# A change to a kernel

A Trainium2 kernel in Tile. Each change is traced through the code before it is run; then its result is given, and at the end why.

## The inputs

From the reference program:

~~~python
D_MODEL = 1024
BATCH = 1
SEQ = 1024
DEPTH = 2
DEC_BATCH = 8
DEC_SEQ = 1
PAST_LEN = 8192
PAGE_SIZE = 128
N_EVEN = (DEPTH + 1) // 2
N_ODD = DEPTH // 2
GLA_HEADS = 4
GLA_DK = D_MODEL // 2 // GLA_HEADS
GLA_DV = D_MODEL // GLA_HEADS
GLA_QK_WIDTH = GLA_HEADS * GLA_DK
GLA_V_WIDTH = GLA_HEADS * GLA_DV
GATE_RANK = 16
GATE_TEMP = 16.0
GLA_CHUNK = 64
SCONV_WIDTH = D_MODEL
SCONV_K = 3
CCONV_WIDTH = D_MODEL
CCONV_K = 31
RMS_EPS = 1e-6
LN_EPS = 1e-5
EVEN_SPLITS = (GLA_QK_WIDTH, GLA_QK_WIDTH, GLA_V_WIDTH, GLA_V_WIDTH, GATE_RANK,
               SCONV_WIDTH, SCONV_WIDTH, SCONV_WIDTH, SCONV_WIDTH)
EVEN_PROJ = sum(EVEN_SPLITS)
EVEN_MIX_WIDTH = GLA_V_WIDTH + SCONV_WIDTH
kernel_name = 'hybrid_gla_shortconv_conformer_decode_step'
_first_inputs = setup_inputs
_narrow_inputs = setup_inputs
~~~

The reference program's inputs, by name, type and shape:

~~~text
x_prompt: float32 [1, 1024, 1024]
x_sample: float32 [8, 1, 1024]
state_gla: float32 [1, 8, 4, 128, 256]
state_sconv: float32 [1, 8, 2, 1024]
state_cconv: float32 [1, 8, 30, 1024]
norm_g: float32 [2, 1024]
w_in_a: float32 [1, 1024, 7184]
w_gate_up: float32 [1, 16, 512]
b_gate_up: float32 [1, 512]
gla_norm_g: float32 [1, 256]
w_sconv: float32 [1, 3, 1024]
w_out_a: float32 [1, 2048, 1024]
w_in_c: float32 [1, 1024, 3072]
b_in_c: float32 [1, 3072]
w_dwconv: float32 [1, 31, 1024]
b_dwconv: float32 [1, 1024]
ln_g: float32 [1, 1024]
ln_b: float32 [1, 1024]
w_out_c: float32 [1, 1024, 1024]
b_out_c: float32 [1, 1024]
final_norm_g: float32 [1024]
~~~

## The kernel

This version passes the check below.

~~~python
from contextlib import ExitStack
import concourse.bass as bass
import concourse.tile as tile
from concourse import mybir
from concourse._compat import with_exitstack
F32 = mybir.dt.float32
F32R = mybir.dt.float32r
I32 = mybir.dt.int32
AF = mybir.ActivationFunctionType
ALU = mybir.AluOpType
PSUM = bass.MemoryType.PSUM
DRAM = bass.MemoryType.DRAM
P = 128
NP = 1024
ND = 8
NT = NP + ND
CH = [(0, 384), (384, 384), (768, 264)]
KT = 8
H = 4
DV = 256
RANK = 16
VW = DV + RANK
PAD = 30
QS = 128.0 ** -0.5
EPS = 1e-6
LEPS = 1e-5
PAR = {}
_o = 0
for _n, _w in (("g0", 8), ("g1", 8), ("bgu", 4), ("gn", 2), ("wsc", 24), ("bic", 24), ("wdw", 248), ("bdw", 8),
               ("lng", 8), ("lnb", 8), ("boc", 8), ("fg", 8), ("eps", 4)):
    PAR[_n] = _o
    _o += _w
NPAR = _o
POOL_TILES = (0, 3, 6)
LN_AT = 5
LN_WAIT = (2, 6, 9)
@with_exitstack
def hybrid_step(ctx, tc, xT, wv, wa, wup, woa, wic, woc, par, ident_d, mask_d, smask_d, sgla, ssc, scc,
                y_o, glap_o, scp_o, ccp_o, glas_o, scs_o, ccs_o):
    nc = tc.nc
    pe, act, dve, pool, sp = nc.tensor, nc.scalar, nc.vector, nc.gpsimd, nc.sync
    ctx.enter_context(tc.manual_schedule(engines={mybir.EngineType.PE}))
    const = ctx.enter_context(tc.tile_pool(name="const", bufs=1))
    abig = ctx.enter_context(tc.tile_pool(name="abig", bufs=1))
    wp = ctx.enter_context(tc.tile_pool(name="wp", bufs=3))
    ring = ctx.enter_context(tc.tile_pool(name="ring", bufs=25))
    mmp = ctx.enter_context(tc.tile_pool(name="mmp", bufs=4, space=PSUM))
    gp = ctx.enter_context(tc.tile_pool(name="gp", bufs=4, space=PSUM))
    dram = ctx.enter_context(tc.tile_pool(name="dram", bufs=1, space=DRAM))
    cnt = [0]
    def nm(s):
        cnt[0] += 1
        return f"{s}{cnt[0]}"
    def T(shape, dt=F32, s="t"):
        return ring.tile(shape, dt, tag="t", name=nm(s))
    def mm_t():
        return mmp.tile([P, 512], F32, tag="mm", name=nm("mm"))
    def g_t():
        return gp.tile([P, 512], F32, tag="g", name=nm("g"))
    prm = const.tile([P, NPAR], F32, tag="prm", name="prm")
    ident = const.tile([P, P], F32, tag="ident", name="ident")
    mask = const.tile([P, P], I32, tag="mask", name="mask")
    misc = const.tile([P, 512], F32, tag="misc", name="misc")
    wup_t = misc[0:RANK, :]
    ones = const.tile([P, P], F32, tag="ones", name="ones")
    scp_t = const.tile([P, KT, 2], F32, tag="scp", name="scp_t")
    al = const.tile([P, 9, RANK], F32, tag="al", name="al")
    def pcol(n, i):
        return prm[:, PAR[n] + i:PAR[n] + i + 1]
    o_d = dram.tile([KT, P, NT], F32, tag="o_d", name="o_d")
    x1_d = dram.tile([KT, P, NT], F32, tag="x1_d", name="x1_d")
    dec_d = dram.tile([H, 3, ND, P], F32, tag="dec_d", name="dec_d")
    jobs = []
    def tick():
        for job in list(jobs):
            if job[1] > 0:
                job[1] -= 1
                continue
            try:
                job[1] = next(job[0]) or 0
            except StopIteration:
                jobs.remove(job)
    def start(gen, wait=0):
        jobs.append([gen, wait])
    def finish():
        while jobs:
            tick()
    def flat(src):
        return src.rearrange("p k c -> p (k c)")
    plan = []
    def plan_w(key, src, e, where=wp):
        plan.append((key, flat(src), src.shape[1] * src.shape[2], e, where))
    def plan_v(h, where=wp):
        for j in range(2):
            plan_w(("v", h, j), wv[h][:, j * 4:(j + 1) * 4, :], pool, where)
    def plan_a(i):
        plan_w(("a", i), wa[i], pool)
    plan_v(0)
    plan_v(1, ring)
    for h in range(H):
        plan_a(4 + h)
        plan_a(h)
        plan_a(8 + 2 * h)
        plan_a(9 + 2 * h)
        if h + 2 < H:
            plan_v(h + 2)
    for i in range(KT):
        for j in (32, 16, 40, 24):
            plan_a(j + i)
    for f in range(KT):
        for j in (1, 0):
            plan_w(("o", f, j), woa[f, j], pool)
    for i in range(KT):
        for j in (8, 0):
            plan_w(("c", j + i), wic[j + i], dve)
    for i in range(KT):
        plan_w(("c", 16 + i), wic[16 + i], dve)
    for f in range(KT):
        plan_w(("f", f), woc[f], pool)
    raws, parts, used = [], [], [0]
    def load_ahead(i):
        while len(raws) < min(i, len(plan)):
            _, src, n, _, _ = plan[len(raws)]
            raw = wp.tile([P, 1088], F32, tag="raw", name=nm("wr"), bufs=2)
            sp.dma_start(out=raw[:, :n], in_=src)
            raws.append(raw)
    def split_ahead(i):
        while len(parts) < min(i, len(plan)):
            load_ahead(len(parts) + 2)
            _, _, n, e, where = plan[len(parts)]
            raw = raws[len(parts)]
            if where is ring:
                h, l = T([P, n], F32R, s="wh"), T([P, n], F32R, s="wl")
            else:
                h = wp.tile([P, 1088], F32R, tag="wh", name=nm("wh"))
                l = wp.tile([P, 1088], F32R, tag="wl", name=nm("wl"))
            act.activation(h[:, :n], raw[:, :n], AF.Copy)
            e.tensor_tensor(out=l[:, :n], in0=raw[:, :n], in1=h[:, :n].bitcast(F32), op=ALU.subtract)
            parts.append((h, l))
    def W(*key, ahead=2):
        i = used[0]
        assert plan[i][0] == key, (plan[i][0], key)
        used[0] += 1
        split_ahead(i + 1 + ahead)
        return parts[i]
    def new_a(s):
        return [abig.tile([P, 2 * KT, n], F32R, tag=f"A{c}", name=nm(s)) for c, (_, n) in enumerate(CH)]
    def unit(c, terms, mid=None):
        ps = mm_t()
        out = ps[:, :CH[c][1]]
        tot = len(terms) * 3
        i = 0
        for wh, wl, xh, xl in terms:
            for w, x in ((wh, xh), (wh, xl), (wl, xh)):
                pe.matmul(out, w, x, start=(i == 0), stop=(i == tot - 1))
                i += 1
                if mid and i == mid[0]:
                    mid[1]()
        return out
    def a_terms(w, a, c):
        h, l = w
        return [(h[:, k * P:(k + 1) * P], l[:, k * P:(k + 1) * P], a[c][:, k, :], a[c][:, KT + k, :])
                for k in range(KT)]
    def units(w, a):
        for c in range(3):
            yield c, slice(CH[c][0], CH[c][0] + CH[c][1]), unit(c, a_terms(w, a, c))
            tick()
    sp.dma_start(out=prm, in_=par)
    xk = [T([P, NT], s="x") for _ in range(KT)]
    A = new_a("A")
    def split_x(c):
        lo, n = CH[c]
        for k in range(KT):
            act.activation(A[c][:, k, :], xk[k][:, lo:lo + n], AF.Copy, scale=pcol("g0", k))
            dve.scalar_tensor_tensor(out=A[c][:, KT + k, :], in0=xk[k][:, lo:lo + n], scalar=pcol("g0", k),
                                     in1=A[c][:, k, :].bitcast(F32), op0=ALU.mult, op1=ALU.subtract)
    def load_x(c):
        lo, n = CH[c]
        for k in range(KT):
            sp.dma_start(out=xk[k][:, lo:lo + n], in_=xT[:, k, lo:lo + n])
    load_ahead(1)
    load_x(0)
    split_ahead(1)
    split_x(0)
    split_ahead(2)
    load_x(1)
    load_x(2)
    split_x(1)
    split_x(2)
    sp.dma_start(out=ident, in_=ident_d)
    sp.dma_start(out=wup_t, in_=wup)
    sp.dma_start(out=mask, in_=mask_d)
    pool.memset(ones, 1.0)
    smask = T([P, NT], s="smask")
    sp.dma_start(out=smask, in_=smask_d)
    scT = T([P, 2, 512], s="scT")
    pool.memset(scT, 0.0)
    alT = T([RANK, NT], s="alT")
    rs = T([P, NT], s="rs")
    rs2 = T([P, NT], s="rs2")
    def v_proj(h):
        w, width = [W("v", h, j, ahead=2 - j) for j in range(2)], VW if h == 0 else DV
        V = [T([P, 4, DV], s="V") for _ in range(2)]
        for t in range(9):
            ps = mm_t()
            c = min(t // 3, 2)
            lo = (t * P if t < 8 else NT - P) - CH[c][0]
            i = 0
            for k in range(KT):
                wh, wl = w[k // 4]
                ks = slice((k % 4) * width, (k % 4 + 1) * width)
                xh = A[c][:, k, lo:lo + P]
                xl = A[c][:, KT + k, lo:lo + P]
                for x, m in ((xh, wh), (xh, wl), (xl, wh)):
                    pe.matmul(ps[:, :width], x, m[:, ks], start=(i == 0), stop=(i == 23))
                    i += 1
            if t < 8:
                dve.tensor_copy(V[t // 4][:, t % 4, :], ps[:, :DV])
            else:
                vd = T([P, DV], s="vd")
                dve.tensor_copy(vd, ps[:, :DV])
            if h == 0:
                act.activation(al[:, t, :], ps[:, DV:VW], AF.Copy)
            tick()
        start(v_dec(h, vd))
        return V
    vT = {}
    def v_dec(h, vd):
        ps = g_t()
        vT[h] = const.tile([P, 2, ND], F32, tag="vT", name=nm("vT"), bufs=3)
        for hf in range(2):
            pe.transpose(ps[:, hf * P:(hf + 1) * P], vd[:, hf * P:(hf + 1) * P], ident)
        act.activation(vT[h], ps[:, 0:DV].rearrange("p (a t) -> p a t", a=2)[:, :, P - ND:], AF.Copy)
        yield
    def rstd_chain(ps, out, inv_n, eps_i):
        act.activation(out, ps, AF.Ln, bias=pcol("eps", eps_i), scale=inv_n)
        act.activation(ps, ps, AF.Identity, bias=pcol("eps", 2 + eps_i), scale=-0.5 * inv_n)
        act.activation(out, out, AF.Exp, scale=-0.5)
        dve.tensor_tensor(out=ps, in0=ps, in1=out, op=ALU.mult)
        dve.tensor_tensor(out=ps, in0=ps, in1=out, op=ALU.mult)
        dve.scalar_tensor_tensor(out=out, in0=ps, scalar=1.5, in1=out, op0=ALU.add, op1=ALU.mult)
    def colsum(terms, c):
        lo, n = CH[c]
        ps = g_t()
        for i, t in enumerate(terms):
            pe.matmul(ps[:, :n], ones, t, start=(i == 0), stop=(i == len(terms) - 1))
        return ps[:, :n]
    def input_rms():
        ss = [T([P, NT], s="ss") for _ in range(2)]
        for j, e in ((0, dve), (1, pool)):
            act.activation(ss[j], xk[j], AF.Square)
            for k in range(j + 2, KT, 2):
                sq = T([P, NT], s="sq")
                act.activation(sq, xk[k], AF.Square)
                e.tensor_tensor(out=ss[j], in0=ss[j], in1=sq, op=ALU.add)
        dve.tensor_tensor(out=ss[0], in0=ss[0], in1=ss[1], op=ALU.add)
        yield 6
        for c, (lo, n) in enumerate(CH):
            rstd_chain(colsum([ss[0][:, lo:lo + n]], c), rs[:, lo:lo + n], 1.0 / 1024, 0)
        act.activation(rs2, rs, AF.Square)
        yield 1
        for grp in range(3):
            ps = g_t()
            for j in range(3):
                t = grp * 3 + j
                pe.transpose(ps[:RANK, j * P:(j + 1) * P], al[:, t, :], ident)
            n, lo = (384, grp * 384) if grp < 2 else (256, 768)
            dve.tensor_tensor(out=alT[:, lo:lo + n], in0=ps[:RANK, :n], in1=rs[:RANK, lo:lo + n], op=ALU.mult)
            if grp == 2:
                dve.tensor_tensor(out=alT[:, NP:NT], in0=ps[:RANK, 3 * P - ND:3 * P], in1=rs[:RANK, NP:NT], op=ALU.mult)
    G = {}
    def gates(h):
        la = T([P, NT], s="la")
        tm = T([P, NT], s="tm")
        for lo, n in CH:
            ps = g_t()
            pe.matmul(ps[:, :n], wup_t[:, h * P:(h + 1) * P], alT[:, lo:lo + n], start=True, stop=True)
            act.activation(tm[:, lo:lo + n], ps[:, :n], AF.Abs, bias=pcol("bgu", h))
            dve.tensor_scalar(out=la[:, lo:lo + n], in0=ps[:, :n], scalar1=pcol("bgu", h), scalar2=0.0,
                              op0=ALU.add, op1=ALU.min)
        act.activation(tm, tm, AF.Exp, scale=-1.0)
        act.activation(tm, tm, AF.Ln, bias=1.0)
        dve.tensor_tensor(out=la, in0=la, in1=tm, op=ALU.subtract)
        b = tm
        dve.tensor_tensor_scan(out=b, data0=smask, data1=la, initial=0.0, op0=ALU.mult, op1=ALU.add)
        E1 = T([P, NT], s="E1")
        act.activation(E1, b, AF.Exp, scale=1.0 / 16)
        bv = b[:, :NP].rearrange("p (c l) -> p c l", l=64)
        E3 = la
        dve.tensor_tensor(out=E3[:, :NP].rearrange("p (c l) -> p c l", l=64),
                          in0=bv[:, :, 63:64].to_broadcast([P, 16, 64]), in1=bv, op=ALU.subtract)
        pool.memset(E3[:, NP:], 0.0)
        E2 = b
        act.activation(E2, b, AF.Exp, scale=-1.0 / 16)
        act.activation(E3, E3, AF.Exp, scale=1.0 / 16)
        sm = const.tile([P, 32], F32, tag="sm", name=nm("sm"), bufs=2)
        dve.tensor_copy(sm[:, 0:16], E1[:, :NP].rearrange("p (c l) -> p c l", l=64)[:, :, 63])
        dve.tensor_copy(sm[:, 16:24], E1[:, NP:])
        smp = sm[:, 0:16].rearrange("p (c t) -> p c t", t=2)
        dve.tensor_tensor(out=sm[:, 24:32], in0=smp[:, :, 0], in1=smp[:, :, 1], op=ALU.mult)
        pool.memset(E1[:, NP:], 1.0)
        pool.tensor_tensor(out=E2, in0=E2, in1=rs2, op=ALU.mult)
        pool.tensor_tensor(out=E3, in0=E3, in1=rs2, op=ALU.mult)
        pool.tensor_tensor(out=E1, in0=E1, in1=rs, op=ALU.mult)
        G[h] = E1, E2, E3, sm
        yield
    def kq_proj(h):
        qe, ke, kd, sm = G[h]
        for c, s, ps in units(W("a", 4 + h), A):
            dve.tensor_tensor(out=ke[:, s], in0=ps, in1=ke[:, s], op=ALU.mult)
            dve.tensor_tensor(out=kd[:, s], in0=ps, in1=kd[:, s], op=ALU.mult)
        for c, s, ps in units(W("a", h), A):
            dve.scalar_tensor_tensor(out=qe[:, s], in0=ps, scalar=QS, in1=qe[:, s], op0=ALU.mult, op1=ALU.mult)
    SG = {}
    def gla(h, V):
        qe, ke, kd, sm = G[h]
        dq = const.tile([P, 3, ND], F32, tag="dq", name=nm("dq"), bufs=2)
        dve.tensor_copy(dq[:, 0, :], qe[:, NP:])
        dve.tensor_copy(dq[:, 1, :], kd[:, NP:])
        dve.tensor_copy(dq[:, 2, :], sm[:, 16:24])
        for Q in range(2):
            c0 = Q * 512
            ps = g_t()
            for j in range(4):
                lo = c0 + j * P
                pe.matmul(ps[:, j * P:(j + 1) * P], ke[:, lo:lo + P], qe[:, lo:lo + P], start=True, stop=True)
                pe.matmul(ps[0:64, j * P + 64:(j + 1) * P], kd[:, lo:lo + 64], qe[:, lo + 64:lo + P],
                          start=True, stop=True)
            dve.copy_predicated(scT[:, Q, :].rearrange("p (a b) -> p a b", a=4),
                                mask.unsqueeze(1).to_broadcast([P, 4, P]), ps.rearrange("p (a b) -> p a b", a=4))
            for tl, half, src in ((kd, 0, 1), (qe, 1, 0)):
                v = tl[:, c0:c0 + 512].rearrange("p (c t l) -> p c t l", t=2, l=64)[:, :, half, :]
                d = sm[:, Q * 8:Q * 8 + 8].rearrange("p (c t) -> p c t", t=2)[:, :, src:src + 1]
                pool.tensor_tensor(out=v, in0=v, in1=d.to_broadcast([P, 4, 64]), op=ALU.mult)
        yield
        kt = T([P, KT, P], s="kt")
        for Q in range(2):
            ps = g_t()
            for j in range(4):
                lo = Q * 512 + j * P
                pe.transpose(ps[:, j * P:(j + 1) * P], kd[:, lo:lo + P], ident)
            act.activation(kt[:, Q * 4:Q * 4 + 4, :].rearrange("p a b -> p (a b)"), ps, AF.Copy)
        ps = g_t()
        pe.transpose(ps[:3 * ND, :P], dq.rearrange("p a b -> p (a b)"), ident)
        dqT = T([3 * ND, P], s="dqT")
        act.activation(dqT, ps[:3 * ND, :P], AF.Copy)
        sp.dma_start(out=dec_d[h].rearrange("j b d -> (j b) d"), in_=dqT)
        bc = []
        for j in (2, 1, 0):
            t = T([P, ND, P], s="bc")
            sp.dma_start(out=t, in_=dec_d[h, j].partition_broadcast(P))
            bc.append(t)
        abc, kbc, qbc = bc
        s0 = [T([P, ND, P], s="s0") for _ in range(2)]
        for hf in range(2):
            sp.dma_start(out=s0[hf], in_=sgla[h, hf])
        yield
        S = [T([P, 4, DV], s="S") for _ in range(2)]
        sv = lambda i: S[i // 4][:, i % 4, :]
        for Q in range(2):
            for jj in range(2):
                ps = g_t()
                for j in range(2):
                    p_ = Q * 4 + jj * 2 + j
                    pe.matmul(ps[:, j * DV:(j + 1) * DV], kt[:, p_, :], V[Q][:, p_ % 4, :], start=True, stop=True)
                for j in range(2):
                    p_ = Q * 4 + jj * 2 + j
                    if p_ == 0:
                        dve.tensor_copy(sv(0), ps[:, :DV])
                    else:
                        dve.scalar_tensor_tensor(out=sv(p_), in0=sv(p_ - 1), scalar=sm[:, 24 + p_:25 + p_],
                                                 in1=ps[:, j * DV:(j + 1) * DV], op0=ALU.mult, op1=ALU.add)
            yield
        sp.dma_start(out=glap_o[h], in_=sv(7))
        o = [T([P, NT], s="o") for _ in range(2)]
        for Q in range(2):
            for hf in range(2):
                ps = g_t()
                hs = slice(hf * P, (hf + 1) * P)
                for j in range(4):
                    p_ = Q * 4 + j
                    lo = Q * 512 + j * P
                    pe.matmul(ps[:, j * P:(j + 1) * P], V[Q][:, j, hs], scT[:, Q, j * P:(j + 1) * P],
                              start=True, stop=(p_ == 0))
                    if p_ > 0:
                        pe.matmul(ps[:, j * P:(j + 1) * P], sv(p_ - 1)[:, hs], qe[:, lo:lo + P], start=False, stop=True)
                act.activation(o[hf][:, Q * 512:(Q + 1) * 512], ps, AF.Copy)
            hf = Q
            pool.tensor_tensor(out=s0[hf], in0=s0[hf], in1=abc, op=ALU.mult)
            for b in range(ND):
                dve.scalar_tensor_tensor(out=s0[hf][:, b, :], in0=kbc[:, b, :], scalar=vT[h][:, hf, b:b + 1],
                                         in1=s0[hf][:, b, :], op0=ALU.mult, op1=ALU.add)
            sp.dma_start(out=glas_o[h, hf], in_=s0[hf])
            if hf == 0:
                yield
        yield
        pr = kbc
        for hf in range(2):
            pool.tensor_tensor(out=pr, in0=s0[hf], in1=qbc, op=ALU.mult)
            dve.tensor_reduce(out=o[hf][:, NP:], in_=pr, axis=mybir.AxisListType.X, op=ALU.add)
        sq = T([P, NT], s="osq")
        rso = T([P, NT], s="rso")
        act.activation(sq, o[0], AF.Square)
        act.activation(rso, o[1], AF.Square)
        dve.tensor_tensor(out=sq, in0=sq, in1=rso, op=ALU.add)
        yield 3
        for c, (lo, n) in enumerate(CH):
            rstd_chain(colsum([sq[:, lo:lo + n]], c), rso[:, lo:lo + n], 1.0 / DV, 0)
        for hf in range(2):
            dve.scalar_tensor_tensor(out=o[hf], in0=o[hf], scalar=pcol("gn", hf), in1=rso, op0=ALU.mult, op1=ALU.mult)
            pool.tensor_tensor(out=o[hf], in0=o[hf], in1=SG[h, hf], op=ALU.mult)
            sp.dma_start(out=o_d[2 * h + hf], in_=o[hf])
    def g_proj(h):
        for hf in range(2):
            sg = T([P, NT], s="sg")
            for c, s, ps in units(W("a", 8 + 2 * h + hf), A):
                dve.tensor_tensor(out=sg[:, s], in0=ps, in1=rs[:, s], op=ALU.mult)
            act.activation(sg, sg, AF.Silu)
            SG[h, hf] = sg
    start(input_rms())
    Vs = [v_proj(0)]
    start(gates(0), 2)
    Vs.append(v_proj(1))
    for h in range(H):
        kq_proj(h)
        start(gla(h, Vs[h]))
        if h + 1 < H:
            start(gates(h + 1), 6 if h + 2 < H else 1)
        g_proj(h)
        if h + 2 < H:
            Vs.append(v_proj(h + 2))
    sscs = const.tile([P, KT, 2, ND], F32, tag="ident", name="sscs")
    scs_t = const.tile([P, KT, 2, ND], F32, tag="mask", name="scs_t")
    sp.dma_start(out=sscs, in_=ssc)
    cupd = const.tile([P, 2, KT, ND], F32, tag="al", name="cupd")
    cu_t, pd = cupd[:, 0], cupd[:, 1]
    late = const.tile([P, 512], F32, tag="misc", name="late")
    cf = late[:, 0:KT * 32].rearrange("p (k r j) -> p k r j", k=KT, r=2)
    ccp_t = late[:, KT * 32:KT * (32 + PAD)].rearrange("p (k j) -> p k j", k=KT)
    def conv_state():
        for j in range(2):
            st = T([P, 4, PAD, ND], s="cst")
            pr = T([P, 4, PAD, ND], s="cpr")
            sp.dma_start(out=st, in_=scc[:, j * 4:j * 4 + 4])
            sp.dma_start(out=ccs_o[:, j * 4:j * 4 + 4, 0:PAD - 1, :], in_=st[:, :, 1:PAD, :])
            yield 1
            for i in range(4):
                w = prm[:, PAR["wdw"] + (j * 4 + i) * 31:PAR["wdw"] + (j * 4 + i) * 31 + PAD]
                pool.tensor_tensor(out=pr[:, i], in0=st[:, i], in1=w.unsqueeze(2).to_broadcast([P, PAD, ND]), op=ALU.mult)
                dve.tensor_reduce(out=pd[:, j * 4 + i, :], in_=pr[:, i].rearrange("p j b -> p b j"),
                                  axis=mybir.AxisListType.X, op=ALU.add)
                yield
        bdw = prm[:, PAR["bdw"]:PAR["bdw"] + KT]
        dve.tensor_tensor(out=pd, in0=pd, in1=bdw.unsqueeze(2).to_broadcast([P, KT, ND]), op=ALU.add)
        wd = prm[:, PAR["wdw"]:PAR["wdw"] + KT * 31].rearrange("p (k j) -> p k j", j=31)
        ev, od = wd[:, :, 0:31:2], wd[:, :, 1:30:2]
        dve.tensor_tensor(out=cf[:, :, 0, 0:15], in0=od, in1=ev[:, :, 0:15], op=ALU.subtract)
        dve.tensor_scalar(out=cf[:, :, 0, 15:16], in0=ev[:, :, 15:16], scalar1=-1.0, scalar2=None, op0=ALU.mult)
        dve.tensor_tensor(out=cf[:, :, 1, 1:16], in0=od, in1=ev[:, :, 1:16], op=ALU.subtract)
        dve.tensor_scalar(out=cf[:, :, 1, 0:1], in0=ev[:, :, 0:1], scalar1=-1.0, scalar2=None, op0=ALU.mult)
    start(conv_state(), 20)
    Bm = []
    for i in range(KT):
        cs = T([P, NT], s="cs")
        for c, s, ps in units(W("a", 32 + i), A):
            dve.tensor_tensor(out=cs[:, s], in0=ps, in1=rs2[:, s], op=ALU.mult)
        ch = T([P, 2 + NT], s="ch")
        pool.memset(ch[:, 0:2], 0.0)
        for c, s, ps in units(W("a", 16 + i), A):
            dve.tensor_tensor(out=ch[:, s.start + 2:s.stop + 2], in0=ps, in1=cs[:, s], op=ALU.mult)
        w3 = [pcol("wsc", i * 3 + j) for j in range(3)]
        y = cs
        act.activation(y[:, :NP], ch[:, 0:NP], AF.Copy, scale=w3[0])
        for j in (1, 2):
            dve.scalar_tensor_tensor(out=y[:, :NP], in0=ch[:, j:j + NP], scalar=w3[j], in1=y[:, :NP],
                                     op0=ALU.mult, op1=ALU.add)
        act.activation(y[:, NP:], sscs[:, i, 0, :], AF.Copy, scale=w3[0])
        dve.scalar_tensor_tensor(out=y[:, NP:], in0=sscs[:, i, 1, :], scalar=w3[1], in1=y[:, NP:],
                                 op0=ALU.mult, op1=ALU.add)
        dve.scalar_tensor_tensor(out=y[:, NP:], in0=ch[:, NP + 2:], scalar=w3[2], in1=y[:, NP:],
                                 op0=ALU.mult, op1=ALU.add)
        pool.tensor_copy(scp_t[:, i, :], ch[:, NP:NP + 2])
        pool.tensor_copy(scs_t[:, i, 0, :], sscs[:, i, 1, :])
        pool.tensor_copy(scs_t[:, i, 1, :], ch[:, NP + 2:])
        zs = T([P, NT], s="zs")
        for c, s, ps in units(W("a", 40 + i), A):
            dve.tensor_tensor(out=zs[:, s], in0=ps, in1=rs[:, s], op=ALU.mult)
        act.activation(zs, zs, AF.Silu)
        pool.tensor_tensor(out=y, in0=y, in1=rs, op=ALU.mult)
        pool.tensor_tensor(out=y, in0=y, in1=zs, op=ALU.mult)
        bh = T([P, NT], F32R, s="bh")
        bl = T([P, NT], F32R, s="bl")
        for c, s, ps in units(W("a", 24 + i), A):
            dve.tensor_tensor(out=y[:, s], in0=ps, in1=y[:, s], op=ALU.mult)
            act.activation(bh[:, s], y[:, s], AF.Copy)
            dve.tensor_tensor(out=bl[:, s], in0=y[:, s], in1=bh[:, s].bitcast(F32), op=ALU.subtract)
        Bm.append((bh, bl))
    sp.dma_start(out=scp_o, in_=scp_t)
    sp.dma_start(out=scs_o, in_=scs_t)
    finish()
    O = new_a("O")
    for c, (lo, n) in enumerate(CH):
        for j in range(4):
            t = T([P, 2, 384], s="ol")
            sp.dma_start(out=t[:, :, :n], in_=o_d[2 * j:2 * j + 2, :, lo:lo + n].rearrange("k p n -> p k n"))
            act.activation(O[c][:, 2 * j:2 * j + 2, :], t[:, :, :n], AF.Copy)
            dve.tensor_tensor(out=O[c][:, KT + 2 * j:KT + 2 * j + 2, :], in0=t[:, :, :n],
                              in1=O[c][:, 2 * j:2 * j + 2, :].bitcast(F32), op=ALU.subtract)
    x1 = []
    ss1 = T([P, NT], s="ss1")
    X = []
    def x1_stat(c):
        lo, n = CH[c]
        rstd_chain(colsum([ss1[:, lo:lo + n]], c), ss1[:, lo:lo + n], 1.0 / 1024, 0)
    def x1_norm(c):
        lo, n = CH[c]
        s = slice(lo, lo + n)
        for k in range(KT):
            dve.scalar_tensor_tensor(out=x1[k][:, s], in0=x1[k][:, s], scalar=pcol("g1", k), in1=ss1[:, s],
                                     op0=ALU.mult, op1=ALU.mult)
            act.activation(X[c][:, k, :], x1[k][:, s], AF.Copy)
            dve.tensor_tensor(out=X[c][:, KT + k, :], in0=x1[k][:, s], in1=X[c][:, k, :].bitcast(F32),
                              op=ALU.subtract)
    for f in range(KT):
        wy = W("o", f, 1)
        wo = W("o", f, 0)
        xt = T([P, NT], s="x1")
        sp.dma_start(out=xt, in_=xT[:, f, :])
        x1.append(xt)
        last = f == KT - 1
        for c, (lo, n) in enumerate(CH):
            s = slice(lo, lo + n)
            terms = [(wy[0][:, k * P:(k + 1) * P], wy[1][:, k * P:(k + 1) * P], Bm[k][0][:, s], Bm[k][1][:, s])
                     for k in range(KT)] + a_terms(wo, O, c)
            ps = unit(c, terms, (20, lambda c=c: x1_stat(c - 1)) if last and c else None)
            dve.tensor_tensor(out=xt[:, s], in0=ps, in1=xt[:, s], op=ALU.add)
            if f == 0:
                act.activation(ss1[:, s], xt[:, s], AF.Square)
            else:
                sq = g_t()
                act.activation(sq[:, :n], xt[:, s], AF.Square)
                dve.tensor_tensor(out=ss1[:, s], in0=sq[:, :n], in1=ss1[:, s], op=ALU.add)
            if last:
                sp.dma_start(out=x1_d[f][:, s], in_=xt[:, s])
                if c == 1:
                    X = new_a("X")
                    x1_norm(0)
                elif c == 2:
                    x1_norm(1)
        if not last:
            sp.dma_start(out=x1_d[f], in_=xt)
    tt = [None] * KT
    bg = {"dve": [], "pool": []}
    def taps(i):
        wd = prm[:, PAR["wdw"] + i * 31:PAR["wdw"] + (i + 1) * 31]
        return lambda j: wd[:, 2 * j:2 * j + 1], lambda r, j: cf[:, i, r, j:j + 1]
    def conv_dve(i, u):
        ev, df = taps(i)
        t = T([P, 1039], s="us")
        us, cm = t[:, 0:527], t[:, 527:1039]
        dve.tensor_tensor(out=us, in0=u[:, 0, 0:527], in1=u[:, 1, 0:527], op=ALU.add)
        yield 0.6
        acc = [g_t() for _ in range(3)]
        act.activation(acc[0], us[:, 0:512], AF.Identity, scale=ev(0), bias=pcol("bdw", i))
        act.activation(acc[1], u[:, 1, 0:512], AF.Copy, scale=df(0, 0))
        act.activation(acc[2], u[:, 0, 0:512], AF.Copy, scale=df(1, 0))
        for j in range(1, 16):
            for a, src, w in ((acc[0], us[:, j:j + 512], ev(j)), (acc[1], u[:, 1, j:j + 512], df(0, j)),
                              (acc[2], u[:, 0, j:j + 512], df(1, j))):
                out = cm if j == 15 and a is acc[0] else a
                dve.scalar_tensor_tensor(out=out, in0=src, scalar=w, in1=a, op0=ALU.mult, op1=ALU.add)
                yield 0.6
        for r in range(2):
            dve.tensor_tensor(out=tt[i][:, r:NP:2], in0=acc[1 + r], in1=cm, op=ALU.add)
            yield 0.6
        add_up(dve, i)
        yield 1.1
    def conv_pool(i, u):
        ev, df = taps(i)
        sm_ = T([P, 527], s="us")
        pool.tensor_tensor(out=sm_, in0=u[:, 0, 0:527], in1=u[:, 1, 0:527], op=ALU.add)
        yield 1.2
        ac = T([P, 2, 512], s="pa")
        cm = T([P, 512], s="pc")
        for j in range(16):
            pr = ac if j == 0 else T([P, 2, 512], s="pr")
            act.activation(pr[:, 0, :], u[:, 1, j:j + 512], AF.Copy, scale=df(0, j))
            act.activation(pr[:, 1, :], u[:, 0, j:j + 512], AF.Copy, scale=df(1, j))
            if j:
                pool.tensor_tensor(out=ac, in0=ac, in1=pr, op=ALU.add)
            pm = cm if j == 0 else T([P, 512], s="pm")
            if j == 0:
                act.activation(cm, sm_[:, 0:512], AF.Identity, scale=ev(0), bias=pcol("bdw", i))
            else:
                act.activation(pm, sm_[:, j:j + 512], AF.Copy, scale=ev(j))
                pool.tensor_tensor(out=cm, in0=cm, in1=pm, op=ALU.add)
                yield 3.5
        pool.tensor_tensor(out=tt[i][:, :NP].rearrange("p (m r) -> p r m", r=2), in0=ac,
                           in1=cm.unsqueeze(1).to_broadcast([P, 2, 512]), op=ALU.add)
        yield 2.3
        add_up(pool, i)
        yield 2.3
    sums = {}
    def add_up(e, i):
        if e not in sums:
            sums[e] = [tt[i], None]
        elif sums[e][1] is None:
            sums[e][1] = T([P, NT], s="S1")
            e.tensor_tensor(out=sums[e][1], in0=sums[e][0], in1=tt[i], op=ALU.add)
        else:
            e.tensor_tensor(out=sums[e][1], in0=sums[e][1], in1=tt[i], op=ALU.add)
    def drain(name, budget):
        q = bg[name]
        while q and budget > 0:
            try:
                budget -= next(q[0])
            except StopIteration:
                q.pop(0)
    def background(c):
        drain("dve", CH[c][1] / 384 * 2.9)
        drain("pool", CH[c][1] / 384 * 3.7)
    def perm(t, lo, hi):
        return t[:, :, lo:hi].rearrange("p r m -> p m r")
    def pairs(t):
        return t.rearrange("p (m r) -> p m r", r=2)
    for i in range(KT):
        sg = T([P, NT], s="sig")
        for c, s, ps in units(W("c", 8 + i), X):
            if i == 0 and c == 0:
                x1_stat(2)
                x1_norm(2)
            act.activation(sg[:, s], ps, AF.Sigmoid, bias=pcol("bic", 8 + i))
            background(c)
        u = T([P, 2, 527], s="u")
        pool.memset(u[:, :, 0:15], 0.0)
        for c, s, ps in units(W("c", i), X):
            lo, n = CH[c]
            n = min(n, NP - lo)
            dve.scalar_tensor_tensor(out=perm(u, (lo + PAD) // 2, (lo + n + PAD) // 2), in0=pairs(ps[:, :n]),
                                     scalar=pcol("bic", i), in1=pairs(sg[:, lo:lo + n]), op0=ALU.add, op1=ALU.mult)
            if c == 2:
                dve.scalar_tensor_tensor(out=cu_t[:, i, :], in0=ps[:, n:], scalar=pcol("bic", i), in1=sg[:, NP:],
                                         op0=ALU.add, op1=ALU.mult)
            background(c)
        pool.tensor_copy(pairs(ccp_t[:, i, :]), perm(u, 512, 527))
        tt[i] = T([P, NT], s="cv")
        dve.scalar_tensor_tensor(out=tt[i][:, NP:], in0=cu_t[:, i, :], scalar=pcol("wdw", i * 31 + 30),
                                 in1=pd[:, i, :], op0=ALU.mult, op1=ALU.add)
        if i in POOL_TILES:
            bg["pool"].append(conv_pool(i, u))
        else:
            bg["dve"].append(conv_dve(i, u))
    sp.dma_start(out=ccp_o, in_=ccp_t)
    sp.dma_start(out=ccs_o[:, :, PAD - 1, :], in_=cu_t)
    ZS = []
    M = [None] * 3
    done = {}
    def ln(c):
        lo, n = CH[c]
        s = slice(lo, lo + n)
        mu = colsum([t[1][:, s] for t in sums.values()], c)
        nmu = T([P, 384], s="nmu")[:, :n]
        act.activation(nmu, mu, AF.Copy, scale=-1.0 / 1024)
        for k in range(KT):
            dve.tensor_tensor(out=tt[k][:, s], in0=tt[k][:, s], in1=nmu, op=ALU.add)
            if k % 2 == 0:
                sq = T([P, 2, 384], s="sqv")[:, :, :n]
            act.activation(sq[:, k % 2], tt[k][:, s], AF.Square)
            if k == 1:
                acc = sq
            elif k % 2:
                dve.tensor_tensor(out=acc, in0=acc, in1=sq, op=ALU.add)
        yield 1
        var = colsum([acc[:, 0], acc[:, 1]], c)
        rstd_chain(var, nmu, 1.0 / 1024, 1)
        for k in range(KT):
            dve.tensor_tensor(out=tt[k][:, s], in0=tt[k][:, s], in1=nmu, op=ALU.mult)
            act.activation(tt[k][:, s], tt[k][:, s], AF.Silu, scale=pcol("lng", k), bias=pcol("lnb", k))
        while len(ZS) < KT or (c, KT - 1) not in done:
            yield
        M[c] = abig.tile([P, 2 * KT, n], F32R, tag=f"A{c}", name=nm("M"))
        for k in range(KT):
            pool.tensor_tensor(out=tt[k][:, s], in0=tt[k][:, s], in1=ZS[k][:, s], op=ALU.mult)
            act.activation(M[c][:, k, :], tt[k][:, s], AF.Copy)
            dve.tensor_tensor(out=M[c][:, KT + k, :], in0=tt[k][:, s], in1=M[c][:, k, :].bitcast(F32),
                              op=ALU.subtract)
    for i in range(KT):
        z = T([P, NT], s="z")
        ZS.append(z)
        if i == LN_AT:
            drain("dve", 1e9)
            drain("pool", 1e9)
            for c in range(3):
                start(ln(c), LN_WAIT[c])
        for c, s, ps in units(W("c", 16 + i), X):
            act.activation(z[:, s], ps, AF.Silu, bias=pcol("bic", 16 + i))
            done[c, i] = True
            background(c)
    x2 = []
    ss2 = T([P, NT], s="ss2")
    def out_c(c, f, w):
        lo, n = CH[c]
        s = slice(lo, lo + n)
        xt = x2[f]
        while M[c] is None:
            tick()
        ps = unit(c, a_terms(w, M, c))
        dve.scalar_tensor_tensor(out=xt[:, s], in0=ps, scalar=pcol("boc", f), in1=xt[:, s], op0=ALU.add, op1=ALU.add)
        if f == 0:
            act.activation(ss2[:, s], xt[:, s], AF.Square)
        else:
            sq = g_t()
            act.activation(sq[:, :n], xt[:, s], AF.Square)
            dve.tensor_tensor(out=ss2[:, s], in0=sq[:, :n], in1=ss2[:, s], op=ALU.add)
        tick()
    def final(c):
        lo, n = CH[c]
        s = slice(lo, lo + n)
        rstd_chain(colsum([ss2[:, s]], c), ss2[:, s], 1.0 / 1024, 0)
        for f in range(KT):
            dve.scalar_tensor_tensor(out=x2[f][:, s], in0=x2[f][:, s], scalar=pcol("fg", f), in1=ss2[:, s],
                                     op0=ALU.mult, op1=ALU.mult)
            sp.dma_start(out=y_o[:, f, s], in_=x2[f][:, s])
        yield
    for fs in ((0, 1, 2), (3,), (4,), (5, 6, 7)):
        ws = []
        for j, f in enumerate(fs):
            xt = T([P, NT], s="x2")
            sp.dma_start(out=xt, in_=x1_d[f])
            x2.append(xt)
            ws.append(W("f", f, ahead=len(fs) - 1 - j if len(fs) > 1 else 2))
        for c in range(3):
            for j, f in enumerate(fs):
                out_c(c, f, ws[j])
            if fs[-1] == KT - 1:
                start(final(c), 0)
    finish()
_OUTS = [(P, KT, NT), (H, P, DV), (P, KT, 2), (P, KT, PAD), (H, 2, P, ND, P), (P, KT, 2, ND), (P, KT, PAD, ND)]
OUT_NAMES = [f"out_{i}_dram" for i in range(len(_OUTS))]
def _layout(inp):
    import numpy as np
    def cols(a):
        return a.reshape(-1, P).T
    x = np.concatenate([inp["x_prompt"][0], inp["x_sample"][:, 0]], axis=0)
    xT = x.T.reshape(KT, P, NT).transpose(1, 0, 2)
    def blocks(w):
        kk, n = w.shape
        return w.reshape(kk // P, P, n // P, P).transpose(2, 1, 0, 3)
    w = inp["w_in_a"][0]
    q, k, v, g, al, hb, gb, gc, zb = np.split(w, np.cumsum([512, 512, 1024, 1024, 16, 1024, 1024, 1024])[:8], axis=1)
    wa = np.concatenate([blocks(t) for t in (q, k, g, hb, gb, gc, zb)], axis=0)
    wv = [v[:, h * DV:(h + 1) * DV] for h in range(H)]
    wv[0] = np.concatenate([wv[0], al], axis=1)
    wv = [t.reshape(KT, P, -1).transpose(1, 0, 2) for t in wv]
    woa = blocks(inp["w_out_a"][0]).reshape(KT, P, 2, KT, P).transpose(0, 2, 1, 3, 4)
    eps = np.tile(np.array([[EPS, LEPS, -0.5 * EPS, -0.5 * LEPS]], np.float32), (P, 1))
    par = np.concatenate([
        cols(inp["norm_g"][0]), cols(inp["norm_g"][1]), cols(inp["b_gate_up"][0]), cols(inp["gla_norm_g"][0]),
        inp["w_sconv"][0].reshape(3, KT, P).transpose(2, 1, 0).reshape(P, -1), cols(inp["b_in_c"][0]),
        inp["w_dwconv"][0].reshape(31, KT, P).transpose(2, 1, 0).reshape(P, -1), cols(inp["b_dwconv"][0]),
        cols(inp["ln_g"][0]), cols(inp["ln_b"][0]), cols(inp["b_out_c"][0]), cols(inp["final_norm_g"]), eps], axis=1)
    m = np.arange(P)
    mask = (m[:, None] <= m[None, :]).astype(np.int32)
    smask = np.ones((P, NT), np.float32)
    smask[:, 0:NP:64] = 0.0
    smask[:, NP:] = 0.0
    return [
        xT, *wv, wa, inp["w_gate_up"][0], woa, blocks(inp["w_in_c"][0]), blocks(inp["w_out_c"][0]), par,
        np.eye(P, dtype=np.float32), mask, smask, inp["state_gla"][0].reshape(ND, H, P, 2, P).transpose(1, 3, 4, 0, 2),
        inp["state_sconv"][0].reshape(ND, 2, KT, P).transpose(3, 2, 1, 0),
        inp["state_cconv"][0].reshape(ND, PAD, KT, P).transpose(3, 2, 1, 0),
    ]
def kernel(**inputs):
    import numpy as np
    import concourse.bacc as _bacc
    from concourse.bass_utils import run_bass_kernel_spmd as _run
    nc = _bacc.Bacc("TRN2", target_bir_lowering=False, num_devices=1)
    arrays, args = {}, []
    for i, a in enumerate(_layout({k: np.asarray(v) for k, v in inputs.items()})):
        a = np.ascontiguousarray(a)
        name = f"in_{i}_dram"
        arrays[name] = a
        args.append(nc.dram_tensor(name, a.shape, mybir.dt.from_np(a.dtype), kind="ExternalInput").ap())
    args = [args[0], args[1:1 + H], *args[1 + H:]]
    for n, shape in zip(OUT_NAMES, _OUTS):
        args.append(nc.dram_tensor(n, shape, F32, kind="ExternalOutput").ap())
    with tile.TileContext(nc) as tc:
        hybrid_step(tc, *args)
    r = _run(nc, [arrays], core_ids=[0])
    y, glap, scp, ccp, glas, scs, ccs = (r.results[0][n] for n in OUT_NAMES)
    y = y.transpose(2, 1, 0).reshape(NT, KT * P)
    c = np.ascontiguousarray
    return (
        c(y[:NP][None]), c(y[NP:][:, None]), c(glap[None, None]),
        c(scp.transpose(2, 1, 0).reshape(1, 1, 2, KT * P)), c(ccp.transpose(2, 1, 0).reshape(1, 1, PAD, KT * P)),
        c(glas.transpose(3, 0, 4, 1, 2).reshape(1, ND, H, P, DV)), c(scs.transpose(3, 2, 1, 0).reshape(1, ND, 2, KT * P)),
        c(ccs.transpose(3, 2, 1, 0).reshape(1, ND, PAD, KT * P)),
    )
~~~

## The check

Each version is built for the chip and then run in the instruction-level simulator with its race detector on. The run must end, and the outputs must be finite and agree with the reference within bounds. A version can fail by a data race, a semaphore race, a deadlock, NaN or inf, wrong values, a read of memory that it has not written, or a refusal by the build. The simulator fills memory that was never written with NaN and refuses most reads of bytes that still belong to an earlier tile. Tile gives a tile its slot at its first write; tiles of one tag take their slots in the order in which the code first writes them, while other ready work may be reordered; a deadlock over slots is found when the kernel is built.

## Change 1, to the kernel above

~~~diff
--- before.py
+++ after.py
@@ -33,13 +33,15 @@
 NPAR = _o
 POOL_TILES = (0, 3, 6)
 LN_AT = 5
+LNEXP, LOG, SILU, SIGMOID = "natural_log_exp_and_others", "natural_log", "silu_and_others", "sigmoid_and_others"
+L1_WL = "ppppdddpdddpdddpdddpdddpp"
 LN_WAIT = (2, 6, 9)
 @with_exitstack
 def hybrid_step(ctx, tc, xT, wv, wa, wup, woa, wic, woc, par, ident_d, mask_d, smask_d, sgla, ssc, scc,
                 y_o, glap_o, scp_o, ccp_o, glas_o, scs_o, ccs_o):
     nc = tc.nc
     pe, act, dve, pool, sp = nc.tensor, nc.scalar, nc.vector, nc.gpsimd, nc.sync
-    ctx.enter_context(tc.manual_schedule(engines={mybir.EngineType.PE}))
+    ctx.enter_context(tc.manual_schedule(engines={mybir.EngineType.PE, mybir.EngineType.Activation}))
     const = ctx.enter_context(tc.tile_pool(name="const", bufs=1))
     abig = ctx.enter_context(tc.tile_pool(name="abig", bufs=1))
     wp = ctx.enter_context(tc.tile_pool(name="wp", bufs=3))
@@ -57,6 +59,11 @@
         return mmp.tile([P, 512], F32, tag="mm", name=nm("mm"))
     def g_t():
         return gp.tile([P, 512], F32, tag="g", name=nm("g"))
+    loaded = [None]
+    def tables(name):
+        if loaded[0] != name:
+            act.preload_act_table_set(name)
+            loaded[0] = name
     prm = const.tile([P, NPAR], F32, tag="prm", name="prm")
     ident = const.tile([P, P], F32, tag="ident", name="ident")
     mask = const.tile([P, P], I32, tag="mask", name="mask")
@@ -110,11 +117,12 @@
     for f in range(KT):
         for j in (1, 0):
             plan_w(("o", f, j), woa[f, j], pool)
+    e = lambda i: pool if L1_WL[i] == "p" else dve
     for i in range(KT):
         for j in (8, 0):
-            plan_w(("c", j + i), wic[j + i], dve)
+            plan_w(("c", j + i), wic[j + i], e(2 * i + (j == 0)))
     for i in range(KT):
-        plan_w(("c", 16 + i), wic[16 + i], dve)
+        plan_w(("c", 16 + i), wic[16 + i], e(16 + i))
     for f in range(KT):
         plan_w(("f", f), woc[f], pool)
     raws, parts, used = [], [], [0]
@@ -180,9 +188,8 @@
             sp.dma_start(out=xk[k][:, lo:lo + n], in_=xT[:, k, lo:lo + n])
     load_ahead(1)
     load_x(0)
-    split_ahead(1)
+    split_ahead(2)
     split_x(0)
-    split_ahead(2)
     load_x(1)
     load_x(2)
     split_x(1)
@@ -199,7 +206,7 @@
     rs = T([P, NT], s="rs")
     rs2 = T([P, NT], s="rs2")
     def v_proj(h):
-        w, width = [W("v", h, j, ahead=2 - j) for j in range(2)], VW if h == 0 else DV
+        w, width = [W("v", h, j, ahead=(2 if h else 3) - j) for j in range(2)], VW if h == 0 else DV
         V = [T([P, 4, DV], s="V") for _ in range(2)]
         for t in range(9):
             ps = mm_t()
@@ -233,6 +240,7 @@
         act.activation(vT[h], ps[:, 0:DV].rearrange("p (a t) -> p a t", a=2)[:, :, P - ND:], AF.Copy)
         yield
     def rstd_chain(ps, out, inv_n, eps_i):
+        tables(LNEXP)
         act.activation(out, ps, AF.Ln, bias=pcol("eps", eps_i), scale=inv_n)
         act.activation(ps, ps, AF.Identity, bias=pcol("eps", 2 + eps_i), scale=-0.5 * inv_n)
         act.activation(out, out, AF.Exp, scale=-0.5)
@@ -278,12 +286,15 @@
             act.activation(tm[:, lo:lo + n], ps[:, :n], AF.Abs, bias=pcol("bgu", h))
             dve.tensor_scalar(out=la[:, lo:lo + n], in0=ps[:, :n], scalar1=pcol("bgu", h), scalar2=0.0,
                               op0=ALU.add, op1=ALU.min)
+        tables(LNEXP)
         act.activation(tm, tm, AF.Exp, scale=-1.0)
+        tables(LOG)
         act.activation(tm, tm, AF.Ln, bias=1.0)
         dve.tensor_tensor(out=la, in0=la, in1=tm, op=ALU.subtract)
         b = tm
         dve.tensor_tensor_scan(out=b, data0=smask, data1=la, initial=0.0, op0=ALU.mult, op1=ALU.add)
         E1 = T([P, NT], s="E1")
+        tables(LNEXP)
         act.activation(E1, b, AF.Exp, scale=1.0 / 16)
         bv = b[:, :NP].rearrange("p (c l) -> p c l", l=64)
         E3 = la
@@ -408,13 +419,14 @@
             rstd_chain(colsum([sq[:, lo:lo + n]], c), rso[:, lo:lo + n], 1.0 / DV, 0)
         for hf in range(2):
             dve.scalar_tensor_tensor(out=o[hf], in0=o[hf], scalar=pcol("gn", hf), in1=rso, op0=ALU.mult, op1=ALU.mult)
-            pool.tensor_tensor(out=o[hf], in0=o[hf], in1=SG[h, hf], op=ALU.mult)
+            dve.tensor_tensor(out=o[hf], in0=o[hf], in1=SG[h, hf], op=ALU.mult)
             sp.dma_start(out=o_d[2 * h + hf], in_=o[hf])
     def g_proj(h):
         for hf in range(2):
             sg = T([P, NT], s="sg")
             for c, s, ps in units(W("a", 8 + 2 * h + hf), A):
                 dve.tensor_tensor(out=sg[:, s], in0=ps, in1=rs[:, s], op=ALU.mult)
+            tables(SILU)
             act.activation(sg, sg, AF.Silu)
             SG[h, hf] = sg
     start(input_rms())
@@ -425,7 +437,7 @@
         kq_proj(h)
         start(gla(h, Vs[h]))
         if h + 1 < H:
-            start(gates(h + 1), 6 if h + 2 < H else 1)
+            start(gates(h + 1), 6 if h + 2 < H else 3)
         g_proj(h)
         if h + 2 < H:
             Vs.append(v_proj(h + 2))
@@ -485,6 +497,7 @@
         zs = T([P, NT], s="zs")
         for c, s, ps in units(W("a", 40 + i), A):
             dve.tensor_tensor(out=zs[:, s], in0=ps, in1=rs[:, s], op=ALU.mult)
+        tables(SILU)
         act.activation(zs, zs, AF.Silu)
         pool.tensor_tensor(out=y, in0=y, in1=rs, op=ALU.mult)
         pool.tensor_tensor(out=y, in0=y, in1=zs, op=ALU.mult)
@@ -519,8 +532,8 @@
             dve.scalar_tensor_tensor(out=x1[k][:, s], in0=x1[k][:, s], scalar=pcol("g1", k), in1=ss1[:, s],
                                      op0=ALU.mult, op1=ALU.mult)
             act.activation(X[c][:, k, :], x1[k][:, s], AF.Copy)
-            dve.tensor_tensor(out=X[c][:, KT + k, :], in0=x1[k][:, s], in1=X[c][:, k, :].bitcast(F32),
-                              op=ALU.subtract)
+            pool.tensor_tensor(out=X[c][:, KT + k, :], in0=x1[k][:, s], in1=X[c][:, k, :].bitcast(F32),
+                               op=ALU.subtract)
     for f in range(KT):
         wy = W("o", f, 1)
         wo = W("o", f, 0)
@@ -617,8 +630,8 @@
             except StopIteration:
                 q.pop(0)
     def background(c):
-        drain("dve", CH[c][1] / 384 * 2.9)
-        drain("pool", CH[c][1] / 384 * 3.7)
+        drain("dve", CH[c][1] / 384 * 3.0)
+        drain("pool", CH[c][1] / 384 * 3.3)
     def perm(t, lo, hi):
         return t[:, :, lo:hi].rearrange("p r m -> p m r")
     def pairs(t):
@@ -629,6 +642,7 @@
             if i == 0 and c == 0:
                 x1_stat(2)
                 x1_norm(2)
+            tables(SIGMOID)
             act.activation(sg[:, s], ps, AF.Sigmoid, bias=pcol("bic", 8 + i))
             background(c)
         u = T([P, 2, 527], s="u")
@@ -675,6 +689,7 @@
         rstd_chain(var, nmu, 1.0 / 1024, 1)
         for k in range(KT):
             dve.tensor_tensor(out=tt[k][:, s], in0=tt[k][:, s], in1=nmu, op=ALU.mult)
+            tables(SILU)
             act.activation(tt[k][:, s], tt[k][:, s], AF.Silu, scale=pcol("lng", k), bias=pcol("lnb", k))
         while len(ZS) < KT or (c, KT - 1) not in done:
             yield
@@ -693,6 +708,7 @@
             for c in range(3):
                 start(ln(c), LN_WAIT[c])
         for c, s, ps in units(W("c", 16 + i), X):
+            tables(SILU)
             act.activation(z[:, s], ps, AF.Silu, bias=pcol("bic", 16 + i))
             done[c, i] = True
             background(c)
@@ -733,7 +749,7 @@
             for j, f in enumerate(fs):
                 out_c(c, f, ws[j])
             if fs[-1] == KT - 1:
-                start(final(c), 0)
+                start(final(c), c % 2)
     finish()
 _OUTS = [(P, KT, NT), (H, P, DV), (P, KT, 2), (P, KT, PAD), (H, 2, P, ND, P), (P, KT, 2, ND), (P, KT, PAD, ND)]
 OUT_NAMES = [f"out_{i}_dram" for i in range(len(_OUTS))]
~~~

### Trace

1. The hunks in order.
- Constants: four table-set names and the string `L1_WL`.
- `manual_schedule` gains Activation, so ScalarE keeps code order.
- `tables()` emits `preload_act_table_set`; no tile is touched.
- The lo-split engine of the "c" weights comes from `L1_WL`; tags raw, wh, wl.
- `split_ahead(2)` moves before `split_x(0)`.
- `v_proj(0)` looks one weight further ahead; ring tag "t", tag raw.
- `tables` calls in `rstd_chain`, `gates`, `g_proj`, the short-conv loop, the sigmoid, `ln`, the z loop.
- `o *= SG` moves from pool to dve.
- `gates(3)` delay 1 becomes 3.
- The lo half of `X` moves from dve to pool.
- `background` budgets: dve 3.0, pool 3.3.
- `final(1)` delay 1.

2. `L1_WL` index. The range is 2i+(j==0) = 0..15, then 16+i = 16..23. The string has 4+4*5+1 = 25 characters, so 23 is inside. The name `e` is a parameter inside `plan_w` and a local inside `split_ahead` and `input_rms`; the lambda shadows nothing used later. The pool split reads raw and h and writes l, all SBUF tiles of `wp`, the form `plan_a` uses for F32R outputs.

3. Engine moves. `X[c]`, `x1[k]` are SBUF (abig, ring), so GpSimd has no PSUM operand. In `x1_norm` the hi half is written by act, read by pool, then by PE in `units(..., X)`; Tile draws those edges from the traced accesses. `o[hf]` and `SG` are SBUF tiles starting at partition 0, legal for DVE. `SG[h, hf]` must exist when `gla` reaches its tail: that resume is at tick 10 after `start(gla)`, and `g_proj` fills both entries after tick 6. Unchanged by the diff.

4. Start-up order on ScalarE. Code order is now: load raw0, load_x(0), split v0.0 (loads raw1), then for v0.1 `load_ahead(3)` loads raw2. Raw has 2 slots; raw2 needs raw0 released, which needs the act copy and pool subtract of split 0, both earlier in code. Split 1 reads raw1, already loaded. `split_x(0)` waits for x DMAs issued before raw2. No backward wait.

5. Deeper lookahead at h=0. `W("v",0,0,ahead=3)` calls `split_ahead(4)`; j=1 gives 1+1+2 = 4. Plan items 2 and 3 are `plan_v(1, ring)`, so wh/wl hold only items 0 and 1 of 3 slots. `load_ahead(3+2)` loads raw4 into raw2's slot, freed by split 2. Ring count during `v_proj(0)`: xk 8, smask, scT, alT, rs, rs2 5, four weight halves 4, V 2, ss 2, up to a few sq, vd: 8+5+4+2+2+1 = 22 plus sq. Each sq is freed by an add written right after it. 25 slots hold this.

6. Does fixed ScalarE order deadlock on wh/wl slots? The split copy of item k needs the slot of wp item k-3 released by PE matmuls. With ahead=2, `W(i)` splits item i+2, needing i-1, whose matmuls precede in code. In the out-projection, `wy = W(i)`, `wo = W(i+1)` splits i+3, which needs the slot of item i, whose matmuls come later in code. This is the suspicion: act copy of item i+3 blocks ScalarE until PE finishes all three chunks of wy.

7. What do those matmuls need from ScalarE? For f=0, i=wy: code order before the loop has the `O` copies on act, already earlier. Matmuls of chunks 0..2 need three mm banks of four; earlier ones are evacuated by DVE adds. But is DVE blocked? DVE is not manually ordered, and its `xt += ps` needs only the DMA and PE. The subtract of the blocked split is on pool ("o" items) and not fixed in order. For f=0..6 the PE completes all chunks without act. mm slots: three from f-1 are freed by DVE adds that need no act. So ScalarE stalls, then proceeds.

8. The last trip, f=7. `wy = W("o",7,1)` splits ("c",8), needing the slot of ("o",6,0): done. `wo = W("o",7,0)` calls `split_ahead(i+1+2)`, which splits ("c",0). Slots: wy7, wo7, c8 hold all three wh slots; c0's `act.activation(h...)` is the first write of a fourth wh tile and waits for wy7's release, after chunk 2's matmuls.

9. Now the PE stream for f=7. Chunk 0 runs 48 matmuls. Chunk 1 calls `unit(c, terms, (20, lambda: x1_stat(0)))`: after matmul 20 it emits `colsum([ss1[:, 0:384]])`, a PE matmul in fixed PE order. It reads `ss1`, whose last update is `dve.tensor_tensor(out=ss1[:, s], in0=sq[:, :n], ...)`, where `sq` is written by `act.activation(sq[:, :n], xt[:, s], AF.Square)` for f=7, c=0. That Square is written after `W("o",7,0)` in code, so on ScalarE it stands behind the c0 copy.

10. The cycle: act copy of c0 waits for a wh slot; wy7's slot frees only after PE matmuls 21..24 of chunk 1 and all of chunk 2; those stand behind the colsum on PE; the colsum waits on the DVE add, which waits on the act Square, which stands behind the copy. Could another slot free first? wo7 is read later still in the same units; c8 is read in the layer-1 loop. `wp` has `bufs=3` and wh gives no override. Before the change ScalarE could run the Square ahead of the copy; with Activation in `manual_schedule` it cannot. No line breaks this ring.

11. Earlier candidates. In `v_proj(h+2)`, j=0 ahead 2 and j=1 ahead 1 both reach i+3, so the split needs item i-1 only. For `v_proj(1)` the items are a4 and none more. Slots hold; no earlier cycle on wh there. Ring pressure in the short-conv loop may add stalls, with the same kind of failure.

12. Tables. The set names `natural_log_exp_and_others` and `sigmoid_and_others` appear in the Trainium skill, "ScalarE: Activation LUTs"; "natural_log" and "silu_and_others" it does not list. The builder's `preload_act_table_set` is not printed, so a refusal there cannot be judged. It would be met at trace time, before scheduling.

13. Remaining moves. `gates(3)` with wait 3 runs at tick 4 of `g_proj(2)`'s 6, so `G[3]` exists for `kq_proj(3)`. `final(1)` with wait 1 runs after its last `out_c`, or in `finish()`. At i == LN_AT both queues are drained fully before `ln`, whatever the budgets.

14. Weighing. The cycle of step 10 follows from printed lines and holds on every schedule once ScalarE keeps code order; it is a slot deadlock, found at build. A refused table name is possible but not shown. The forecast is a deadlock at f=7 of the out-projection.

Verdict before the run: it deadlocks (chance of passing: 10 in 100).

### Result

The version deadlocked.

~~~text
DeadlockException: Deadlock detected!
Tile wh714_7705 (needed by I-7707, InstActivation from kernel.py::145) is waiting for a slot of tag 'wh' of pool 'wp' (bufs=3); all of that tag's slots are held by wh698_7525, wh701_7531, wh711_7699.
Tile wr729_7942 (needed by I-7943, InstDMACopy from kernel.py::133) is waiting for a slot of tag 'raw' of pool 'wp' (bufs=2); all of that tag's slots are held by wr710_7697, wr713_7703.
If the tiles on a line above must be live at the same time, raise bufs= for their tag or give some of them another tag.
  line 803, in kernel: with tile.TileContext(nc) as tc:
~~~

## Trying a fix

Steps 8 to 10 found this fault: `wh714` is the hi half of ("c", 0), and the holders `wh698`, `wh701`, `wh711` belong to ("o", 7, 1), ("o", 7, 0) and ("c", 8). The `wr729` line follows from it. The repair must move that split behind the last trip's matmuls.

~~~diff
--- before.py
+++ after.py
@@ -537,5 +537,5 @@
     for f in range(KT):
         wy = W("o", f, 1)
-        wo = W("o", f, 0)
+        wo = W("o", f, 0, ahead=1 if f == KT - 1 else 2)
         xt = T([P, NT], s="x1")
         sp.dma_start(out=xt, in_=xT[:, f, :])
~~~

On the last trip `W("o", 7, 0)` now finds ("c", 8) already split and writes nothing. `W("c", 8)` splits ("c", 0) and ("c", 9), whose wh and wl slots come free through matmuls earlier in code. Later splits need only finished items. The ring tag counts at most 25 in `ln` and with eight x2 tiles, so a hidden slot wait is the main risk, along with values under the chosen table sets; both look smaller than the chance of a pass. Chance of passing: 83 in 100.

The patched version passed the check.

The run confirms that the three slots suffice once the last trip splits nothing beyond ("c", 8); the patched version was not run on a chip. The try's "must" is too strict: a fourth slot for `wh` and `wl`, where SBUF has room, would break the same ring, as the message's last hint says; that was not run. For the check the patch cures the fault. It gives up preparing ("c", 0) during that trip's matmuls. Trips 0 to 6 keep the same lookahead, where ScalarE still waits for wy's slot; no matmul of those trips needs later ScalarE work, so they need no mending.

## Why change 1 failed

The rule, from the code and the message: a first write on an engine in fixed order may not wait for a slot whose release needs later work of that engine. Before the change the lookahead of the out-projection was the same, but ScalarE was free to run the Square first. The Trainium skill, "PSUM — Partial Sum Buffer", states that ScalarE's queue is strict FIFO and that matmuls keep program order.

On a chip. The build stops while the instructions are being ordered, so no program exists and nothing reaches a chip.

The trace in hindsight. Steps 8 to 10 decided it, with the right trip and tiles.

Step 2 is false in "25 characters": the string has 24, and index 23 is still inside.

Step 3 is false in "that resume is at tick 10": `yield 3` falls at tick 7, three ticks count down, and the resume is tick 11. `SG` is still filled in time.

Step 10 is false in "all of chunk 2": wy is read by the first 24 of that chunk's 48 matmuls. The cycle stands.

Step 10 assumed that the unprinted `manual_schedule` fixes code order; the deadlock bears that out. Step 12's doubt is settled: the build reached scheduling, and the patched version keeps every table name. It also keeps the ring use doubted in step 11, and passes.

To carry over. When an engine is added to `manual_schedule`, count the live tiles of each tag at every first write on that engine, the new tile included. Where the count exceeds `bufs`, check on every loop trip, the special last one included, whether the release needs an instruction written later on the same engine.
